# A change to a kernel

A Trainium2 kernel in Tile. Each change is traced through the code before it is run; then its result is given, and at the end why.

## The inputs

From the reference program:

~~~python
D_MODEL = 1024
BATCH = 1
SEQ = 512
DEPTH = 2
DEC_BATCH = 8
DEC_SEQ = 8
PAST_LEN = 4096
PAGE_SIZE = 128
N_MIXERS = 2
N_HGRN = (DEPTH + 1) // 2
N_S5 = DEPTH // 2
HG_HEAD_DIM = 128
HG_HEADS = D_MODEL // HG_HEAD_DIM
HG_QK_SCALE = HG_HEAD_DIM ** -0.5
CHUNK = 16
S5_GROUP = 16
S5_GROUPS = D_MODEL // S5_GROUP
S5_STATE = 64
D_FF = -(-8 * D_MODEL // (3 * 256)) * 256
PLE_DIM = 256
ALPHA = (2 * DEPTH) ** 0.25
BETA = (8 * DEPTH) ** -0.25
LN_EPS = 1e-5
RMS_EPS = 1e-6
kernel_name = 'hgrn2_s5_hybrid_decoder_step'
~~~

The reference program's inputs, by name, type and shape:

~~~text
x_prompt: float32 [1, 512, 1024]
x_sample: float32 [8, 8, 1024]
state_hgrn: float32 [1, 8, 8, 128, 128]
state_s5_re: float32 [1, 8, 64, 64]
state_s5_im: float32 [1, 8, 64, 64]
p_prompt: float32 [2, 1, 512, 256]
p_sample: float32 [2, 8, 8, 256]
hg_w_in: float32 [1, 1024, 4096]
hg_lower_bounds: float32 [1, 1024]
hg_gnorm_w: float32 [1, 128]
hg_w_out: float32 [1, 1024, 1024]
s5_a_re: float32 [1, 64, 64]
s5_a_im: float32 [1, 64, 64]
s5_b_re: float32 [1, 64, 64, 16]
s5_b_im: float32 [1, 64, 64, 16]
s5_c_re: float32 [1, 64, 16, 64]
s5_c_im: float32 [1, 64, 16, 64]
s5_d: float32 [1, 1024]
s5_log_step: float32 [1, 64]
s5_w_glu: float32 [1, 1024, 2048]
ln_mix_w: float32 [2, 1024]
ln_mix_b: float32 [2, 1024]
ffn_w_gate_up: float32 [2, 1024, 5632]
ffn_w_down: float32 [2, 2816, 1024]
ln_ffn_w: float32 [2, 1024]
ln_ffn_b: float32 [2, 1024]
ple_w_proj: float32 [2, 256, 1024]
ple_w_gate: float32 [2, 1024, 1024]
ple_norm_w: float32 [2, 1024]
~~~

## The kernel

This version passes the check below. Parts that the changes do not touch are left out, as marked.

~~~python
import math
from contextlib import ExitStack, contextmanager
import concourse.bass as bass
import concourse.tile as tile
from concourse import mybir
from concourse._compat import with_exitstack
FP32 = mybir.dt.float32
FP32R = mybir.dt.float32r
BF16 = mybir.dt.bfloat16
U32 = mybir.dt.uint32
ACT = mybir.ActivationFunctionType
OP = mybir.AluOpType
D = 1024
KD = D // 128
T = 576
NB = 288
NP = 512
H = 8
DFF = 2816
NF = DFF // 128
CHUNKS = [list(range(0, 8)), list(range(8, 16)), list(range(16, 22))]
ALPHA = 4.0 ** 0.25
QK = 128 ** -0.5
LN_EPS = 1e-5
RMS_EPS = 1e-6
NG = 64
BLOCKS = [[(0, 224), (512, 576)], [(224, 512)]]
KA = 28
R_W = 5
R_RAW = 2
LOAD_MM = 12
SPLIT_MM = 5
LOAD_S5 = 30
SPLIT_S5 = 14
SCAN_STEPS = 14
OCT = 7
ZFIRST = 4
LNEXP = "natural_log_exp_and_others"
# ... lines 39 to 74 left out
def ple_proj_order(i):
    return [("ple_w_proj", i, k, m * 128) for m in range(KD) for k in range(2)]
def ffn_order():
    out = []
    for c, fs in enumerate(CHUNKS):
        for j, f in enumerate(fs):
            out.append(("up", c, f))
            if j == 0 and c:
                out.append(("down", c - 1, None))
    out.append(("down", len(CHUNKS) - 1, None))
    return out
N_SLOTS = len(weight_order()) // 8
@with_exitstack
def hybrid_decoder_kernel(ctx: ExitStack, tc: tile.TileContext, a: dict):
    nc = tc.nc
    ctx.enter_context(tc.manual_schedule())
    const = ctx.enter_context(tc.tile_pool(name="const", bufs=1))
    xp = ctx.enter_context(tc.tile_pool(name="xp", bufs=1))
    wp = ctx.enter_context(tc.tile_pool(name="wp", bufs=1))
    psum = ctx.enter_context(tc.tile_pool(name="psum", bufs=1, space=bass.MemoryType.PSUM))
    def bank(tag, bufs):
        return psum.tile([128, 512], FP32, tag=tag, name=tag, bufs=bufs)
    def mm_bank():
        return bank("mm", 4)
    def tr_bank():
        return bank("tr", 2)
    cst = const.tile([128, 352], FP32, name="cst")
# ... lines 102 to 106 left out
    vec = const.tile([128, 11, KD], FP32, name="vec")
    nc.sync.dma_start(vec, a["vec"])
    eps = const.tile([128, 4], FP32, name="eps")
# ... lines 110 to 113 left out
    EPS_LN, EPS_RMS, ONE, ZERO = (eps[:, i:i + 1] for i in range(4))
    ones = {}
    for n in (128, 512, 1024):
        ones[n] = const.tile([128, 128], FP32, name=f"ones{n}")
        nc.vector.memset(ones[n], 1.0 / n)
    sgn = const.tile([128, 2], FP32, name="sgn")
# ... lines 120 to 123 left out
    SGN, NSG = sgn[:, 0:1], sgn[:, 1:2]
    xf_t = xp.tile([128, KD * T], FP32, name="xf")
    xf = xf_t.rearrange("p (b k c) -> p b k c", b=2, k=KD)
    xfh = xf_t.rearrange("p (k c) -> p k c", k=KD)
    XH, XL = {}, {}
    def block_tiles(kind, dtype, tiles, blk):
        tiles[blk] = XS[0].tile([128, KD, NB], dtype, tag=f"{kind}{blk}", name=f"{kind}{blk}")
        return tiles[blk]
    XS = []
    def act(out, in_, func, bias=None, scale=1.0):
        nc.scalar.activation(out, in_, func, bias=ZERO if bias is None else bias, scale=scale)
    def copy(out, in_):
        nc.scalar.activation(out, in_, ACT.Copy)
    def tt(out, x, y, op, eng=None):
        (eng or nc.vector).tensor_tensor(out, x, y, op=op)
    def stt(out, x, s, y, op0, op1):
        nc.vector.scalar_tensor_tensor(out, x, s, y, op0=op0, op1=op1)
    def f32(ap):
        return ap.bitcast(FP32)
    raw_t, hi_t, lo_t, owner = {}, {}, {}, {}
# ... lines 144 to 147 left out
    def w_dma():
        i = st["dma"]
        if i >= N_SLOTS:
            return
        st["dma"] += 1
        raw_t[i] = wp.tile([128, 1024], FP32, tag="wraw", name="wraw", bufs=R_RAW)
        st["queue"].dma_start(raw_t[i], a["w"][i])
        loaded[i] = st["t"]
    def w_conv(force=False):
# ... lines 157 to 167 left out
        pool, _, bufs, _ = rings[n]
# ... lines 169 to 172 left out
        hi_t[i] = pool.tile([128, 1024], FP32R, tag="whi" + n, name="whi", bufs=bufs)
        lo_t[i] = pool.tile([128, 1024], FP32R, tag="wlo" + n, name="wlo", bufs=bufs)
# ... lines 175 to 179 left out
    def passed(n):
        st["t"] += n
        w_conv()
    @contextmanager
    def more_weights(bufs, limit):
        with tc.tile_pool(name="wx", bufs=bufs) as pool:
            rings["ext"] = [pool, bufs, bufs, limit]
            yield
            assert pos["freed"] >= limit
            del rings["ext"]
    pos = {"i": 0, "freed": 0}
    def take(n):
        p = pos["i"]
        pos["i"] += n
        return p
    def w_ap(p, width=128):
        s, o = divmod(p, 8)
        while s not in hi_t:
            w_conv(True)
        return hi_t[s][:, o * 128:o * 128 + width], lo_t[s][:, o * 128:o * 128 + width]
    def free_to(p):
        while (pos["freed"] + 1) * 8 <= p:
            n = owner.pop(pos["freed"])
            pos["freed"] += 1
            rings[n][1] += 1
    def mm3(out, whi, wlo, rhi, rlo, start, stop):
        nc.tensor.matmul(out, whi, rhi, start=start, stop=False)
        nc.tensor.matmul(out, whi, rlo, start=False, stop=False)
        nc.tensor.matmul(out, wlo, rhi, start=False, stop=stop)
        passed(1)
    def unit(out, p, ks, rh, rl, blk, first=True, last=True):
        n = len(ks)
        for j, k in enumerate(ks):
            hi, lo = w_ap(p + j)
            mm3(out, hi, lo, rh(k, blk), rl(k, blk), first and j == 0, last and j == n - 1)
            yield
    later, tails, slow = [], {}, []
    def after(n, blk, fn):
        later.append([n, blk, fn])
    def tick():
        for it in list(later):
            it[0] -= 1
            if it[0] <= 0:
                later.remove(it)
                it[2]()
        for b in list(tails):
            step(tails[b])
    def settle(blk):
        for it in list(later):
            if it[1] == blk:
                later.remove(it)
                it[2]()
        if blk in tails:
            run(tails.pop(blk))
    def go(g):
        for n, _ in enumerate(g):
            if n % 2:
                tick()
    def run(g):
        for _ in g:
            pass
    def step(g, n=1):
        for _ in range(n):
            if next(g, StopIteration) is StopIteration:
                return False
        return True
    def cols(blk):
        return slice(blk * NB, blk * NB + NB)
    def x_hi(k, blk):
        return XH[blk][:, k, :]
    def x_lo(k, blk):
        return XL[blk][:, k, :]
    class LayerNorm:
        def __init__(self, pool, blk, w, b, permute):
            self.pool, self.blk, self.w, self.b, self.permute = pool, blk, w, b, permute
            self.cs = None
        def t(self, tag, bufs=2):
            return self.pool.tile([128, NB], FP32, tag=tag, name=tag, bufs=bufs)
        def y(self, m):
            return xf[:, self.blk, m, :]
# ... lines 260 to 273 left out
        def start(self):
            tails[self.blk] = self.tail()
            step(tails[self.blk])
# ... lines 277 to 327 left out
        def rest(self, m):
            hi = XH[self.blk][:, m, :]
            tt(XL[self.blk][:, m, :], self.y(m), f32(hi), OP.subtract, nc.gpsimd if m % 2 else None)
    def hgrn():
        es = ExitStack()
        hp = es.enter_context(tc.tile_pool(name="hp", bufs=1))
# ... lines 334 to 336 left out
        for l in (16, 32, 64, 128):
            segm[l] = hp.tile([128, T], BF16, name=f"seg{l}")
# ... lines 339 to 342 left out
        for i in range(2):
            t1 = hp.tile([128, 4, 128], FP32, name=f"att{i}")
            nc.gpsimd.memset(t1, 0.0)
            att_sb.append(t1)
            t2 = hp.tile([128, 64], FP32, name=f"ats{i}")
            nc.gpsimd.memset(t2, 0.0)
            ats_sb.append(t2)
        lbt = hp.tile([128, 5, KD], FP32, name="lbt")
# ... lines 351 to 357 left out
        def t576(tag, bufs=1):
            return hp.tile([128, T], FP32, tag=tag, name=tag, bufs=bufs)
        V = {}
        hd = {}
        def two_units(p, ks=range(KD)):
            pss = []
            for blk in range(2):
                ps = mm_bank()
                pss.append(ps)
                yield from unit(ps[:, :NB], p, list(ks), lambda k, b: xhih[:, k, cols(b)],
                                lambda k, b: xloh[:, k, cols(b)], blk)
            free_to(p + 8)
            hd["ps"] = pss
        def proj(h):
            if h % 2 == 0:
                p = take(16)
                V[h // 2] = hp.tile([128, 5, 256], FP32, tag="V", name="V", bufs=2)
# ... lines 375 to 390 left out
            L = t576("L")
# ... lines 392 to 402 left out
            qg = hp.tile([128, 2, T], FP32, tag="qg", name="qg", bufs=2)
# ... lines 404 to 412 left out
            KL = hp.tile([128, 768], FP32, tag="KL", name="KL")
# ... lines 414 to 425 left out
            QH, KH = t576("QH"), t576("KH")
            QL = hp.tile([128, 768], FP32, tag="QL", name="QL")
# ... lines 428 to 455 left out
            S0 = hp.tile([128, 8, 128], FP32, tag="S0", name="S0", bufs=2)
            nc.sync.dma_start(S0, a["s0"][h])
            d.update(KH=KH, QH=QH, KL=KL, QL=QL, K2=K2, Q2=Q2, E2=E2, gs=gs, S0=S0)
            yield
        def scan(h):
# ... lines 461 to 463 left out
            kT = hp.tile([128, 5, 128], FP32, tag="kT", name="kT")
# ... lines 465 to 492 left out
            S = hp.tile([128, 4, 128], FP32, tag="S", name="S")
            copy(S[:, 0, :], ps[:, 0:128])
            for j in range(1, 4):
                stt(S[:, j, :], S[:, j - 1, :], E2[:, j * 128 + 127:j * 128 + 128], ps[:, j * 128:j * 128 + 128],
                    OP.mult, OP.add)
            nc.sync.dma_start(a["hgp"][h], S[:, 3, :])
            vm = hp.tile([128, 8, 128], FP32, tag="vm", name="vm")
            nc.gpsimd.tensor_tensor(vm[64:128], Vh[64:128, 4:5, :].to_broadcast([64, 8, 128]),
# ... lines 501 to 519 left out
            So = hp.tile([128, 8, 128], FP32, tag="So", name="So")
            for half in range(2):
# ... lines 522 to 527 left out
                yield
            nc.sync.dma_start(a["hgs"][h], So)
            r = t576("r")
            for blk in range(2):
                ps = tr_bank()
                nc.tensor.matmul(ps[:, :NB], ones[128], sq[:, blk * NB:blk * NB + NB], start=True, stop=True)
                c = slice(blk * NB, blk * NB + NB)
                act(r[:, c], ps[:, :NB], ACT.Ln, bias=EPS_RMS)
            act(r, r, ACT.Exp, scale=-0.5)
# ... lines 537 to 544 left out
        for h in range(H):
            total = 88 if h % 2 == 0 else 48
            n = done = 0
            for _ in proj(h):
                n += 1
                while g is not None and done < (n - 8) * SCAN_STEPS / (total - 10):
                    step(g)
                    done += 1
            if g is not None:
                run(g)
            g = scan(h)
        xq.close()
        XS.append(ctx.enter_context(tc.tile_pool(name="xs", bufs=1, side="right")))
        for b in range(2):
# ... lines 559 to 563 left out
    def split_head(m):
        for b in range(2):
            n = 0
            for t0, t1 in BLOCKS[b]:
                o, c = xfh[:, m, t0:t1], slice(n, n + t1 - t0)
                n += t1 - t0
                copy(XH[b][:, m, c], o)
                tt(XL[b][:, m, c], o, f32(XH[b][:, m, c]), OP.subtract)
    def residual(m, blk, ps):
        y = xf[:, blk, m, :]
        stt(y, y, ALPHA, ps, OP.mult, OP.add)
    norm_pool = []
    def open_norm(w, b, permute):
        cm = tc.tile_pool(name="lnp", bufs=2, side="right")
        norm_pool.append(cm)
        pool = cm.__enter__()
        return [LayerNorm(pool, blk, w, b, permute) for blk in range(2)]
    def close_norm():
        norm_pool.pop().__exit__(None, None, None)
    def mix_out():
        es, g = hgrn()
        p0 = take(64)
        held = []
        for m in range(4):
            ps = mm_bank()
            held.append(ps)
            for _ in unit(ps[:, :NB], p0 + m * 8, list(range(7)), x_hi, x_lo, 0, last=False):
                step(g)
        run(g)
        es.close()
        ln = open_norm(1, 2, False)
        split_head(7)
        for blk in range(2):
            n = 0
            for t0, t1 in BLOCKS[blk]:
                for m in range(0, KD, 4):
                    nc.sync.dma_start(xf[:, blk, m:m + 4, n:n + t1 - t0], a["xt"][:, m:m + 4, t0:t1])
                n += t1 - t0
        with more_weights(4, (p0 + 64) // 8):
            for blk in range(2):
                for m in range(KD):
                    if blk == 0 and m < 4:
                        ps = held[m]
                        run(unit(ps[:, :NB], p0 + m * 8 + 7, [7], x_hi, x_lo, 0, first=False))
                    else:
                        ps = mm_bank()
                        go(unit(ps[:, :NB], p0 + m * 8, list(range(KD)), x_hi, x_lo, blk))
# ... lines 611 to 614 left out
    def ffn(i, first, background=None, before_norm=None):
        es = ExitStack()
        fp = es.enter_context(tc.tile_pool(name="fp", bufs=2))
        es2 = ExitStack()
        bg = iter(())
        hhi, hlo = {}, {}
        def h_hi(f, blk):
            return hhi[f][:, cols(blk)]
        def h_lo(f, blk):
            return hlo[f][:, cols(blk)]
        def act_units(f, blk, psg, psu):
            c = cols(blk)
            if blk == 0:
                hhi[f] = fp.tile([128, T], FP32R, tag="hhi", name="hhi", bufs=10)
                hlo[f] = fp.tile([128, T], FP32R, tag="hlo", name="hlo", bufs=10)
            s = fp.tile([128, NB], FP32, tag="fs", name="fs", bufs=2)
            act(s, psg[:, :NB], ACT.Silu)
            tt(s, s, psu[:, :NB], OP.mult)
            copy(hhi[f][:, c], s)
            tt(hlo[f][:, c], s, f32(hhi[f][:, c]), OP.subtract)
        order = ffn_order()
        n = 0
        while n < len(order):
            kind, c, f = order[n]
            if kind == "up":
                fs = [f]
                p = pos["i"]
                if n == 0:
                    fs = CHUNKS[0][:first]
                    n += first - 1
                    es2.enter_context(more_weights(2 * first - R_W, p // 8 + 2 * first))
                take(16 * len(fs))
                for blk in range(2):
# ... lines 648 to 651 left out
                    for j, ff in enumerate(fs):
# ... lines 653 to 657 left out
                        if blk == 1:
                            free_to(p + 16 * j + 16)
                        step(bg, 2)
                if len(fs) > 1:
                    es2.close()
                    if background:
                        bg = background(es2)
            else:
                ks = CHUNKS[c]
                nk = len(ks)
                p = take(nk * KD)
                if c < len(CHUNKS) - 1:
                    for m in range(KD):
                        for blk in range(2):
                            ps = mm_bank()
                            go(unit(ps[:, :NB], p + m * nk, ks, h_hi, h_lo, blk))
                            y = xf[:, blk, m, :]
                            if c == 0:
                                residual(m, blk, ps[:, :NB])
                            else:
                                tt(y, y, ps[:, :NB], OP.add)
                            step(bg, 2)
                        free_to(p + m * nk + nk)
                else:
                    split = before_norm() if before_norm else None
                    ln = open_norm(5 + 2 * i, 6 + 2 * i, i == 0)
                    for blk in range(2):
                        for m in range(KD):
                            ps = mm_bank()
                            go(unit(ps[:, :NB], p + m * nk, ks, h_hi, h_lo, blk))
                            if blk == 1:
                                free_to(p + m * nk + nk)
                            y = xf[:, blk, m, :]
                            tt(y, y, ps[:, :NB], OP.add)
                            ln[blk].added(m)
# ... lines 693 to 695 left out
            if n == len(order) - 3:
                run(bg)
                es2.close()
                es2.enter_context(more_weights(2, (pos["i"] + 16 * 2 + len(CHUNKS[-1]) * KD) // 8))
        es2.close()
        es.close()
    def embeddings(i, pool):
        raw, hi, lo = (pool.tile([128, 2, T], d, tag=n, name=n)
                       for n, d in (("praw", FP32), ("phi", FP32R), ("plo", FP32R)))
        nc.gpsimd.dma_start(raw, a["p"][i])
        def split():
            for k in range(2):
                copy(hi[:, k], raw[:, k])
                tt(lo[:, k], raw[:, k], f32(hi[:, k]), OP.subtract)
        return (hi, lo), split
    def ple_proj(pj, pin):
        hi, lo = pin
        p = take(16)
        for m in range(KD):
            for blk in range(2):
                ps = mm_bank()
                run(unit(ps[:, :NB], p + 2 * m, [0, 1], lambda k, b: hi[:, k, cols(b)],
                         lambda k, b: lo[:, k, cols(b)], blk))
                copy(pj[:, m, cols(blk)], ps[:, :NB])
                yield
            free_to(p + 2 * m + 2)
    def ple_gate(i, pj, pp, order, emit, second=None):
        p = take(64)
        qs = [None, None]
        def gated(m, blk, ps):
            s = pp.tile([128, NB], FP32, tag="ps", name="ps", bufs=2)
            act(s, ps[:, :NB], ACT.Sigmoid)
            e = pj[:, m, cols(blk)]
            tt(e, e, s, OP.mult)
            if m == 0:
                qs[blk] = pp.tile([128, NB], FP32, tag="pq", name="pq", bufs=2)
                act(qs[blk], e, ACT.Square)
            else:
                sq = pp.tile([128, NB], FP32, tag="psq", name="psq", bufs=1)
                act(sq, e, ACT.Square)
                tt(qs[blk], qs[blk], sq, OP.add)
        def finish(blk, light=False):
            ps = tr_bank()
            nc.tensor.matmul(ps[:, :NB], ones[1024], qs[blk], start=True, stop=True)
            r = pp.tile([128, NB], FP32, tag="pr", name="pr", bufs=1)
# ... lines 741 to 745 left out
            for m in range(KD):
                e = pj[:, m, cols(blk)]
                if light:
                    act(e, e, ACT.Identity, scale=vec[:, 9 + i, m:m + 1])
                    tt(e, e, r, OP.mult, nc.gpsimd)
                else:
                    stt(e, e, vec[:, 9 + i, m:m + 1], r, OP.mult, OP.mult)
                tt(xf[:, blk, m, :], xf[:, blk, m, :], e, OP.add, nc.gpsimd if light or m % 2 else None)
                emit(m, blk)
                if light or m % 4 == 3:
                    yield
        def start(blk, light=False):
            tails[blk] = finish(blk, light)
            step(tails[blk])
        for blk, m in order:
            if m == 0:
# ... lines 762 to 772 left out
                after(3, 2, lambda: start(0))
        return start
    zw_d = nc.dram_tensor("zw_scratch", (128, NG, 128), FP32).ap()
    mg_d = nc.dram_tensor("mg_scratch", (128, NG, 128), FP32).ap()
    cl_d = nc.dram_tensor("cl_scratch", (128, NG, 128), FP32).ap()
    wt_d = nc.dram_tensor("wt_scratch", (8 * NG, 128), FP32).ap()
    u_d = nc.dram_tensor("u_scratch", (2, NG, 16, 8, 36), FP32).ap()
    y_d = nc.dram_tensor("y_scratch", (2, NG, 16, 8, 36), FP32).ap()
    lam8 = const.tile([128, 2, NG], FP32, name="lam8")
    ZL = const.tile([128, NG, 10], FP32, name="zl")
    def s5_prep(es):
        sp = es.enter_context(tc.tile_pool(name="sp", bufs=1))
        return s5_prep_steps(sp)
    def s5_prep_steps(sp):
        def s64(name):
            return sp.tile([128, NG], FP32, name=name)
        par = sp.tile([128, 3, NG], FP32, name="par")
        nc.gpsimd.dma_start(par, a["s5p"])
        are, aim = par[:, 0], par[:, 1]
        V = nc.vector
# ... lines 793 to 799 left out
        MAGIC = 12582912.0
# ... lines 801 to 814 left out
        lr = sp.tile([128, 9, NG], FP32, name="lr")
        li = sp.tile([128, 9, NG], FP32, name="li")
# ... lines 817 to 851 left out
        for half, (x, y) in enumerate(((cr, ci), (ci, cr))):
            hs = slice(64 * half, 64 * half + 64)
            V.tensor_copy(cA[hs], x[hs])
            V.tensor_copy(cB[hs], y[hs])
# ... lines 856 to 858 left out
        wri = sp.tile([128, 8, NG], FP32, tag="big", name="wri", bufs=2)
# ... lines 860 to 868 left out
        wts = sp.tile([128, 4, 128], FP32, tag="big", name="wts", bufs=2)
# ... lines 870 to 872 left out
        zt = sp.tile([16, 112], FP32, name="zt")
        V.memset(zt, 0.0)
        for s in range(1, 8):
            nc.gpsimd.dma_start(mg_d[16 * s:16 * s + 16, :, 0:16 * s],
                                zt[:, None, 0:16 * s].to_broadcast([16, NG, 16 * s]))
        yield
        sd = sp.tile([128, 16], FP32, name="sd")
        nc.gpsimd.dma_start(sd, a["s5d"])
        bst = []
        for j in range(3):
            t = sp.tile([128, 5, 16], FP32, name=f"bst{j}")
            V.memset(t, 0.0)
            bst.append(t)
        kt = {}
        ld, cls = {}, {}
        def load(b):
            bc = sp.tile([128, 4, 4, 16], FP32, tag="bc", name="bc", bufs=2)
            nc.sync.dma_start(bc, a["s5bc"][:, b])
            wr = sp.tile([128, 4, 2, 64], FP32, tag="wr", name="wr", bufs=2)
            nc.sync.dma_start(wr, bass.AP(tensor=wt_d.tensor, offset=wt_d.offset + 4 * b * 128,
                                          ap=[[NG * 128, 8], [0, 16], [1, 512]]))
            bt = sp.tile([128, 4, 2, 64], FP32, tag="bT", name="bT", bufs=2)
            sbt = a["s5bt"]
            nc.sync.dma_start(bt, bass.AP(tensor=sbt.tensor, offset=sbt.offset + b * 512,
                                          ap=[[0, 8], [NG * 128, 16], [1, 512]]))
            ld[b] = bc, wr, bt
        def coeffs(b):
            bc, wr, bt = ld[b]
            g = slice(4 * b, 4 * b + 4)
            t = sp.tile([128, 4, 16], FP32, tag="bt", name="bt")
            bs = bst[b % 3]
# ... lines 904 to 906 left out
            cl = sp.tile([128, 4, 9, 16], FP32, tag="cl", name="cl", bufs=3)
            ct = sp.tile([128, 4, 9, 16], FP32, tag="big", name="ct", bufs=2)
            sh = [128, 4, 9, 16]
            for dst, x, y in ((cl, bc[:, 2], lr), (ct, bc[:, 3], li)):
                tt(dst, x[:, :, None, :].to_broadcast(sh),
                   y[:, :, g].rearrange("p t g -> p g t")[:, :, :, None].to_broadcast(sh), OP.mult)
            tt(cl, cl, ct, OP.add)
            nc.gpsimd.dma_start(cl_d[:, g, :].rearrange("p g (t c) -> p g t c", t=8), cl[:, :, 1:9, :])
            cls[b] = cl
        def inputs(b):
            bc, wr, bt = ld.pop(b)
            g = slice(4 * b, 4 * b + 4)
            zw = sp.tile([128, 4, 2, 64], FP32, tag="zw", name="zw", bufs=1)
            z2 = sp.tile([128, 4, 2, 64], FP32, tag="big", name="z2", bufs=2)
            tt(zw, wr[:, :, 0:1, :].to_broadcast([128, 4, 2, 64]), bt, OP.mult)
            tt(z2[:, :, 0], wr[:, :, 1], bt[:, :, 1], OP.mult)
            tt(z2[:, :, 1], wr[:, :, 1], bt[:, :, 0], OP.mult)
            tt(zw[:, :, 0], zw[:, :, 0], z2[:, :, 0], OP.subtract)
            stt(zw[:, :, 1], zw[:, :, 1], -1.0, z2[:, :, 1], OP.mult, OP.subtract)
            nc.gpsimd.dma_start(zw_d[:, g, :], zw.rearrange("p g r k -> p g (r k)"))
        def lag_kernels(b):
            cl = cls.pop(b)
            half, bb = divmod(b, 8)
            if bb == 0:
                kt[half] = sp.tile([128, 8, 128], FP32, name="kt", tag="kt", bufs=2)
            ps = tr_bank()
            bf = bst[b % 3].rearrange("p g c -> p (g c)")
            for j in range(4):
                nc.tensor.matmul(ps[32 * j:32 * j + 32, 0:128], bf[:, 16 * j:16 * j + 32],
                                 cl[:, j, 0:8, :].rearrange("p t c -> p (t c)"), start=True, stop=True)
            copy(kt[half][:, bb, :], ps[:, 0:128])
            stt(kt[half][:, bb, 0:16], idpat, sd[:, b:b + 1], kt[half][:, bb, 0:16], OP.mult, OP.add)
        def toeplitz(half, s, j):
            dst = mg_d[16 * s:16 * s + 16].rearrange("c (b j) k -> c b j k", j=4)
            nc.gpsimd.dma_start(dst[:, half * 8:half * 8 + 8, j, 16 * s:128],
                                kt[half][32 * j:32 * j + 16, :, 0:128 - 16 * s])
# ... lines 943 to 962 left out
            if len(todo) % 4 == 0:
                yield
    U, HS = {}, {}
    def chunk_tiles(kind, tiles, blk):
        t = block_tiles(kind, FP32, {}, blk)
        tiles[blk] = t.rearrange("p k c -> p (k c)").rearrange("p (g k) -> p g k", k=36)
    def s5_emit(m, blk):
        nc.sync.dma_start(u_d[blk, 8 * m:8 * m + 8].rearrange("g c s k -> (g c) (s k)"), xf[:, blk, m, :])
        if m == 5:
            chunk_tiles("xh", U, blk)
        if m in (5, 7):
            g = slice(0, 32) if m == 5 else slice(32, 64)
            for s in range(8):
                nc.sync.dma_start(U[blk][16 * s:16 * s + 16, g], u_d[blk, g, :, s, :].rearrange("g c k -> c g k"))
    def products(w, o, x):
        ps = mm_bank()
        xo = x[:, 8 * o:8 * o + 8, :].rearrange("p g k -> p (g k)")
        for j in range(8):
            c = slice(36 * j, min(36 * j + 64, NB))
            for r in (0, 64):
                nc.tensor.matmul(ps[r:r + 64, c], w[:, j, r:r + 64], xo[:, c], start=True, stop=True)
                passed(0.2)
        return ps[:, :NB].rearrange("p (g k) -> p g k", k=36)
    def octet(pool, src, o, tag, bufs, eng=None):
        t = pool.tile([128, 8, 128], FP32, tag=tag, name=tag, bufs=bufs)
        (eng or nc.sync).dma_start(t, src[:, 8 * o:8 * o + 8, :])
        return t
    def z_part(blk, o, zw):
        v = products(zw, o, U[blk])
        g = slice(8 * o, 8 * o + 8)
        if blk == 0:
            copy(HS[0][:, g, 1:KA], v[:, :, 0:KA - 1])
            copy(ZL[:, g, 0:9], v[:, :, KA - 1:36])
        else:
            copy(HS[1][:, g, 1:36], v[:, :, 0:35])
            copy(ZL[:, g, 9:10], v[:, :, 35:36])
    def lag_part(blk, o, mg):
        v = products(mg, o, U[blk])
        copy(U[blk][:, 8 * o:8 * o + 8, :], v)
    def out_part(blk, o, cl, y_tile):
        v = products(cl, o, HS[blk])
        y = U[blk][:, 8 * o:8 * o + 8, :]
        tt(y, y, v, OP.add)
        if o % 4 == 0:
            stage["y"] = y_tile()
        act(stage["y"][:, 8 * (o % 4):8 * (o % 4) + 8, :], y, ACT.Gelu_apprx_tanh)
        if o % 4 == 3:
            g = slice(8 * (o - 3), 8 * (o + 1))
            for t in range(8):
                nc.sync.dma_start(y_d[blk, g, :, t, :].rearrange("g c k -> c g k"),
                                    stage["y"][16 * t:16 * t + 16])
    stage = {}
    def y_load(blk, m, pool):
        yt = pool.tile([128, NB], FP32, tag="yt", name="yt", bufs=3)
        nc.sync.dma_start(yt, y_d[blk, 8 * m:8 * m + 8].rearrange("g c s k -> (g c) (s k)"))
        yield
        if m == 0:
            block_tiles("xh", FP32R, XH, blk)
            block_tiles("xl", FP32R, XL, blk)
        copy(XH[blk][:, m, :], yt)
        tt(XL[blk][:, m, :], yt, f32(XH[blk][:, m, :]), OP.subtract, nc.gpsimd if m % 2 else None)
    def chunk_state(j):
        return HS[0][:, :, j] if j < KA else HS[1][:, :, j - KA]
    def advance(out, hj, z, n=None, work=None):
        def b(t):
            return t if n is None else t[:, :, None].to_broadcast([128, NG, n])
        sh = [128, NG] if n is None else [128, NG, n]
        m, c = work or [const.tile(sh, FP32, tag=t, name=t, bufs=2) for t in ("am", "ac")]
        lrb, lib = b(lam8[:, 0]), b(lam8[:, 1])
        tt(m, hj, lrb, OP.mult)
        tt(c[0:64], hj[64:128], lib[64:128], OP.mult)
        tt(c[64:128], hj[0:64], lib[0:64], OP.mult)
        tt(m, m, z, OP.add)
        tt(out, m, c, OP.add)
    def chunk_scan(j0, j1):
        for j in range(j0, j1):
            advance(chunk_state(j + 1), chunk_state(j), ZL[:, :, 0] if j + 1 == KA else chunk_state(j + 1))
            yield
    def layer0_to_1():
        right = ExitStack()
        pins = []
        def before_norm():
            pool = right.enter_context(tc.tile_pool(name="p0", bufs=1, side="right"))
            pin, split = embeddings(0, pool)
            pins.append(pin)
            return split
        ffn(0, 4, s5_prep, before_norm)
        left = ExitStack()
        pp = left.enter_context(tc.tile_pool(name="pp0", bufs=1))
        pj = pp.tile([128, KD, T], FP32, name="pj")
        for _ in ple_proj(pj, pins[0]):
            tick()
        s5 = {}
        def second():
            right.close()
            st.update(queue=nc.gpsimd, load=LOAD_S5, limit=(pos["i"] + 16) // 8)
            zp = right.enter_context(tc.tile_pool(name="zp", bufs=1, side="right"))
            s5["zw"] = [octet(zp, zw_d, o, "zw", 8, nc.gpsimd) for o in range(8)]
            s5["zp"] = zp
            s5["pin"], split = embeddings(1, zp)
            after(24, 1, split)
        with more_weights(3, (pos["i"] + 64) // 8):
            start = ple_gate(0, pj, pp, [(b, m) for b in range(2) for m in range(KD)], s5_emit, second)
        st.update(lo=nc.gpsimd, split=SPLIT_S5)
        def octets(pool, bufs, uses, aside=()):
            ring = []
            def load():
                n = len(ring)
                if n < len(uses):
                    src, o = uses[n]
                    ring.append(octet(pool, src, o, "oct", bufs, nc.gpsimd if n in aside else None))
            for _ in range(bufs):
                load()
            for n, (_, o) in enumerate(uses):
                yield o, ring[n]
                load()
        def eights(src):
            return [(src, o) for o in range(8)]
        op = right.enter_context(tc.tile_pool(name="op", bufs=1, side="right"))
        ring = octets(op, OCT, eights(mg_d) + eights(cl_d), [OCT])
        first = next(ring)
        settle(0)
        for b in range(2):
            chunk_tiles("xl", HS, b)
        nc.vector.memset(HS[0][:, :, 0:1], 0.0)
        for o in range(8):
            z_part(0, o, s5["zw"][o])
            if o == 1:
                start(1, True)
            elif o > 1:
                step(tails[1], 2)
        settle(1)
        run(chunk_scan(1, KA))
        lag_part(0, *first)
        for _ in range(OCT - 1):
            lag_part(0, *next(ring))
        st.update(limit=N_SLOTS)
        left.close()
        pj1 = left.enter_context(tc.tile_pool(name="pp1", bufs=1)).tile([128, KD, T], FP32, name="pj1")
        work = ExitStack()
        wk = work.enter_context(tc.tile_pool(name="wk", bufs=1))
        ytags = ["praw", "phi"]
        def y_tile():
            t = s5["zp"].tile([128, 32, 36], FP32, tag=ytags[0], name="yo")
            ytags.reverse()
            return t
        def samples(tag, n=1):
            t = s5["zp"].tile([128, n, NG, 8], FP32, tag=tag, name="sm")
            return [t[:, i] for i in range(n)]
        h0, = samples("praw")
        nc.gpsimd.dma_start(h0, a["h0"])
        nc.vector.tensor_scalar(HS[0][:, :, KA:36], h0, NSG, None, op0=OP.mult)
        proj = ple_proj(pj1, s5["pin"])
        step(proj, 10)
        for _ in range(8 - OCT):
            lag_part(0, *next(ring))
        run(proj)
        for o in range(ZFIRST):
            z_part(1, o, s5["zw"][o])
        y_loads = [[y_load(b, m, wk) for m in range(KD)] for b in range(2)]
        for o in range(8):
            out_part(0, *next(ring), y_tile)
            if o == 6:
                for m in range(3):
                    step(y_loads[0][m])
        run(ring)
        so, tmp = samples("plo", 2)
        advance(so, HS[0][:, :, KA:36], ZL[:, :, 1:9], 8, (so, tmp))
        nc.vector.tensor_scalar(so, so, NSG, None, op0=OP.mult)
        nc.gpsimd.dma_start(a["s5s"], so)
        scan = chunk_scan(KA, 63)
        def y_in(b, m):
            run(y_loads[b][m])
            if m < 5:
                step(y_loads[b][m + 3])
        for o in range(ZFIRST, 8):
            z_part(1, o, s5["zw"][o])
            y_in(0, o - ZFIRST)
        right.close()
        late = work.enter_context(tc.tile_pool(name="late", bufs=1))
        ring = octets(late, 4, eights(mg_d) + eights(cl_d))
        first = next(ring)
        def y_tile():
            return late.tile([128, 32, 36], FP32, tag="yo", name="yo", bufs=2)
        for m in range(8 - ZFIRST, KD):
            y_in(0, m)
            step(scan)
        po = wk.tile([128, NG], FP32, name="po")
        def last_states():
            yield from scan
            advance(po, chunk_state(63), ZL[:, :, 9])
            nc.vector.tensor_scalar(po, po, NSG, None, op0=OP.mult)
            nc.gpsimd.dma_start(a["s5o"], po)
            yield
        tails["scan"] = last_states()
        ln = open_norm(3, 4, False)
        gp = work.enter_context(tc.tile_pool(name="gp", bufs=1))
        p0 = take(128)
        with more_weights(3, (p0 + 128) // 8):
            for blk, m in [(b, m) for h in (0, 4) for b in range(2) for m in range(h, h + 4)]:
                p = p0 + 16 * m
                if (blk, m) == (0, 3):
                    settle("scan")
                    st.update(queue=nc.sync, lo=nc.vector, load=LOAD_MM, split=SPLIT_MM)
                    for _ in range(8):
                        out_part(1, *next(ring), y_tile)
                    run(ring)
                    for y in y_loads[1][:3]:
                        step(y)
                pss = []
                for n in range(2):
                    pss.append(mm_bank())
                    g = unit(pss[n][:, :NB], p + 8 * n, list(range(KD)), x_hi, x_lo, blk)
                    if (blk, m) == (0, 0):
                        for k, _ in enumerate(g):
                            if k % 2:
                                lag_part(1, *(first or next(ring)))
                                first = None
                                tick()
                                tick()
                    else:
                        go(g)
                psv, psg = pss
                if blk == 1:
                    free_to(p + 16)
                if (blk, m) == (0, 3):
                    for n in range(KD):
                        y_in(1, n)
                s = gp.tile([128, NB], FP32, tag="gs", name="gs", bufs=3)
                act(s, psg[:, :NB], ACT.Sigmoid)
                tt(s, s, psv[:, :NB], OP.mult)
                residual(m, blk, s)
                ln[blk].added(m)
        work.close()
        return left, pj1
    def y_emit(m, blk):
        nc.sync.dma_start(a["y"][:, m, blk * NB:blk * NB + NB], xf[:, blk, m, :])
    xq = ExitStack()
    xqp = xq.enter_context(tc.tile_pool(name="xq", bufs=1, side="right"))
    xhih = xqp.tile([128, KD, T], FP32R, name="xhi")
    xloh = xqp.tile([128, KD, T], FP32R, name="xlo")
    for k in range(KD):
        nc.sync.dma_start(xfh[:, k, :], a["xt"][:, k, :])
        if k == 3:
            for _ in range(R_RAW):
# ... lines 1208 to 1219 left out
    pp = left.enter_context(tc.tile_pool(name="pp2", bufs=1))
# ... lines 1221 to 1224 left out
    settle(1)
    left.close()
_OUTS = [
    ("y", (128, KD, T)),
    ("hgp", (H, 128, 128)),
    ("hgs", (H, 128, 8, 128)),
    ("s5o", (128, NG)),
    ("s5s", (128, NG, 8)),
]
def _order():
    return [t for b in BLOCKS for t0, t1 in b for t in range(t0, t1)]
def _layout(i):
    import numpy as np
    def arr(n):
        return np.asarray(i[n])
    c = np.ascontiguousarray
    z = {}
    order = weight_order()
    w = np.empty((N_SLOTS, 128, 8, 128), np.float32)
    src = {n: arr(n) for n in ("hg_w_in", "hg_w_out", "s5_w_glu", "ffn_w_gate_up", "ffn_w_down", "ple_w_proj",
                               "ple_w_gate")}
    for j, (n, l, k, col) in enumerate(order):
        w[j // 8, :, j % 8, :] = src[n][l, k * 128:k * 128 + 128, col:col + 128]
    z["w"] = w.reshape(N_SLOTS, 128, 1024)
    def tokens(p, s):
        return np.concatenate([p.reshape(NP, -1), s.reshape(64, -1)], 0)
    def feat(x):
        return x.T.reshape(-1, 128, T).transpose(1, 0, 2)
    def perm(x):
        sh = x.shape[:-1]
        return x[..., _order()].reshape(*sh, 2, 36, 8).swapaxes(-1, -2).reshape(*sh, T)
    z["xt"] = c(feat(tokens(arr("x_prompt"), arr("x_sample"))))
    pp, ps = arr("p_prompt"), arr("p_sample")
    z["p"] = c(np.stack([perm(feat(tokens(pp[l], ps[l]))) for l in range(2)]))
    def cols(v):
        return v.reshape(KD, 128).T
    vs = [arr("hg_lower_bounds")[0]]
    for n in ("ln_mix", "ln_ffn"):
        for l in range(2):
            vs += [arr(n + "_w")[l], arr(n + "_b")[l]]
    vs += [arr("ple_norm_w")[0], arr("ple_norm_w")[1]]
    z["vec"] = c(np.stack([cols(v) for v in vs], 1))
    cst = np.zeros((128, 352), np.float32)
    cst[:, 0:128] = np.eye(128)
    q = np.arange(128)
    for b in range(8):
        cst[64 + 8 * b:72 + 8 * b, 128 + b] = 1.0
    for p in range(128):
        if p % 32 < 16:
            cst[p, 136 + p % 32] = 1.0
    cst[:, 152] = arr("hg_gnorm_w")[0]
    cst[:, 160:288] = q[:, None] <= q[None, :]
    s, t = np.arange(64)[:, None], np.arange(64)[None, :]
    cst[64:, 288:352] = (s // 8 == t // 8) & (s <= t)
    z["cst"] = cst
    z["s0"] = c(arr("state_hgrn")[0].transpose(1, 2, 0, 3))
    def rip(re, im):
        return np.concatenate([re, im], 0)
    are, aim = arr("s5_a_re")[0].T, arr("s5_a_im")[0].T
    ls = np.broadcast_to(arr("s5_log_step")[0][None, :], (64, NG))
    z["s5p"] = c(np.stack([rip(x, x) for x in (are, aim, ls)], 1))
    br, bi = (arr(n)[0].transpose(1, 0, 2) for n in ("s5_b_re", "s5_b_im"))
    cr, ci = (arr(n)[0].transpose(2, 0, 1) for n in ("s5_c_re", "s5_c_im"))
    bc = np.stack([rip(br, bi), rip(bi, br), rip(cr, ci), rip(ci, cr)], 1)
    z["s5bc"] = c(bc.reshape(128, 4, 16, 4, 16).transpose(0, 2, 1, 3, 4))
    z["s5bt"] = c(np.stack([arr(n)[0].transpose(2, 0, 1) for n in ("s5_b_re", "s5_b_im")], 2))
    d = arr("s5_d")[0].reshape(16, 4, 16)
    sd = np.zeros((4, 32, 16), np.float32)
    sd[:, :16, :] = d.transpose(1, 2, 0)
    z["s5d"] = c(sd.reshape(128, 16))
    z["h0"] = c(rip(*(arr(n)[0].transpose(2, 1, 0) for n in ("state_s5_re", "state_s5_im"))))
    return z
def _unlayout(r):
    import numpy as np
    y = np.empty((T, D), np.float32)
    y[_order()] = np.asarray(r["y"]).reshape(128, KD, 2, 8, 36).transpose(2, 4, 3, 1, 0).reshape(T, D)
    c = np.ascontiguousarray
    hgs = np.asarray(r["hgs"]).transpose(2, 0, 1, 3)
    o, s = np.asarray(r["s5o"]), np.asarray(r["s5s"])
    return (c(y[:NP])[None], c(y[NP:]).reshape(8, 8, D), c(r["hgp"])[None, None],
            c(o[:64].T)[None, None], c(o[64:].T)[None, None],
            c(hgs)[None], c(s[:64].transpose(2, 1, 0))[None], c(s[64:].transpose(2, 1, 0))[None])
def kernel(**inputs):
    import numpy as np
    import concourse.bacc as bacc
    from concourse.bass_utils import run_bass_kernel_spmd
# ... lines 1311 to 1313 left out
    for n, v in ins.items():
        aps[n] = nc.dram_tensor(f"in_{n}_dram", v.shape, mybir.dt.from_np(v.dtype), kind="ExternalInput").ap()
        arrays[f"in_{n}_dram"] = v
    for n, shape in _OUTS:
        aps[n] = nc.dram_tensor(f"out_{n}_dram", shape, FP32, kind="ExternalOutput").ap()
# ... lines 1319 to 1323 left out
~~~

## The check

Each version is built for the chip and then run in the instruction-level simulator with its race detector on. The run must end, and the outputs must be finite and agree with the reference within bounds. A version can fail by a data race, a semaphore race, a deadlock, NaN or inf, wrong values, a read of memory that it has not written, or a refusal by the build. The simulator fills memory that was never written with NaN and refuses most reads of bytes that still belong to an earlier tile. Tile gives a tile its slot at its first write; tiles of one tag take their slots in the order in which the code first writes them, while other ready work may be reordered; a deadlock over slots is found when the kernel is built.

## Change 1, to the kernel above

~~~diff
--- before.py
+++ after.py
@@ -776,8 +776,8 @@
     mg_d = nc.dram_tensor("mg_scratch", (128, NG, 128), FP32).ap()
     cl_d = nc.dram_tensor("cl_scratch", (128, NG, 128), FP32).ap()
     wt_d = nc.dram_tensor("wt_scratch", (8 * NG, 128), FP32).ap()
-    u_d = nc.dram_tensor("u_scratch", (2, NG, 16, 8, 36), FP32).ap()
-    y_d = nc.dram_tensor("y_scratch", (2, NG, 16, 8, 36), FP32).ap()
+    u_d = nc.dram_tensor("u_scratch", (2, KD, 8, 16, 8, 36), FP32).ap()
+    y_d = nc.dram_tensor("y_scratch", (2, KD, 8, 16, 8, 36), FP32).ap()
     lam8 = const.tile([128, 2, NG], FP32, name="lam8")
     ZL = const.tile([128, NG, 10], FP32, name="zl")
     def s5_prep(es):
@@ -966,14 +966,18 @@
     def chunk_tiles(kind, tiles, blk):
         t = block_tiles(kind, FP32, {}, blk)
         tiles[blk] = t.rearrange("p k c -> p (k c)").rearrange("p (g k) -> p g k", k=36)
+    def feature_rows(scratch):
+        return scratch.rearrange("s c g k -> (c g) s k")
+    def step_rows(scratch):
+        return scratch.rearrange("s c g k -> (s c) (g k)")
     def s5_emit(m, blk):
-        nc.sync.dma_start(u_d[blk, 8 * m:8 * m + 8].rearrange("g c s k -> (g c) (s k)"), xf[:, blk, m, :])
-        if m == 5:
+        nc.sync.dma_start(feature_rows(u_d[blk, m]), xf[:, blk, m, :].rearrange("p (s k) -> p s k", k=36))
+        if m == 2:
             chunk_tiles("xh", U, blk)
-        if m in (5, 7):
-            g = slice(0, 32) if m == 5 else slice(32, 64)
-            for s in range(8):
-                nc.sync.dma_start(U[blk][16 * s:16 * s + 16, g], u_d[blk, g, :, s, :].rearrange("g c k -> c g k"))
+        for n in range(KD) if m == KD - 1 else ():
+            u_load(n, blk)
+    def u_load(m, blk):
+        nc.sync.dma_start(U[blk][:, 8 * m:8 * m + 8, :].rearrange("p g k -> p (g k)"), step_rows(u_d[blk, m]))
     def products(w, o, x):
         ps = mm_bank()
         xo = x[:, 8 * o:8 * o + 8, :].rearrange("p g k -> p (g k)")
@@ -999,28 +1003,23 @@
     def lag_part(blk, o, mg):
         v = products(mg, o, U[blk])
         copy(U[blk][:, 8 * o:8 * o + 8, :], v)
-    def out_part(blk, o, cl, y_tile):
+    def out_part(blk, o, cl, pool):
         v = products(cl, o, HS[blk])
         y = U[blk][:, 8 * o:8 * o + 8, :]
         tt(y, y, v, OP.add)
-        if o % 4 == 0:
-            stage["y"] = y_tile()
-        act(stage["y"][:, 8 * (o % 4):8 * (o % 4) + 8, :], y, ACT.Gelu_apprx_tanh)
-        if o % 4 == 3:
-            g = slice(8 * (o - 3), 8 * (o + 1))
-            for t in range(8):
-                nc.sync.dma_start(y_d[blk, g, :, t, :].rearrange("g c k -> c g k"),
-                                    stage["y"][16 * t:16 * t + 16])
-    stage = {}
+        t = pool.tile([128, 8, 36], FP32, tag="yo", name="yo", bufs=3)
+        act(t, y, ACT.Gelu_apprx_tanh)
+        nc.sync.dma_start(step_rows(y_d[blk, o]), t.rearrange("p g k -> p (g k)"))
     def y_load(blk, m, pool):
         yt = pool.tile([128, NB], FP32, tag="yt", name="yt", bufs=3)
-        nc.sync.dma_start(yt, y_d[blk, 8 * m:8 * m + 8].rearrange("g c s k -> (g c) (s k)"))
+        nc.sync.dma_start(yt.rearrange("p (s k) -> p s k", k=36), feature_rows(y_d[blk, m]))
         yield
         if m == 0:
             block_tiles("xh", FP32R, XH, blk)
             block_tiles("xl", FP32R, XL, blk)
         copy(XH[blk][:, m, :], yt)
         tt(XL[blk][:, m, :], yt, f32(XH[blk][:, m, :]), OP.subtract, nc.gpsimd if m % 2 else None)
+        yield
     def chunk_state(j):
         return HS[0][:, :, j] if j < KA else HS[1][:, :, j - KA]
     def advance(out, hj, z, n=None, work=None):
@@ -1101,11 +1100,6 @@
         pj1 = left.enter_context(tc.tile_pool(name="pp1", bufs=1)).tile([128, KD, T], FP32, name="pj1")
         work = ExitStack()
         wk = work.enter_context(tc.tile_pool(name="wk", bufs=1))
-        ytags = ["praw", "phi"]
-        def y_tile():
-            t = s5["zp"].tile([128, 32, 36], FP32, tag=ytags[0], name="yo")
-            ytags.reverse()
-            return t
         def samples(tag, n=1):
             t = s5["zp"].tile([128, n, NG, 8], FP32, tag=tag, name="sm")
             return [t[:, i] for i in range(n)]
@@ -1120,32 +1114,29 @@
         for o in range(ZFIRST):
             z_part(1, o, s5["zw"][o])
         y_loads = [[y_load(b, m, wk) for m in range(KD)] for b in range(2)]
+        def y_step(b, o):
+            if 0 <= o - 4 < KD:
+                step(y_loads[b][o - 4])
+            if 0 <= o - 2 < KD:
+                step(y_loads[b][o - 2])
         for o in range(8):
-            out_part(0, *next(ring), y_tile)
-            if o == 6:
-                for m in range(3):
-                    step(y_loads[0][m])
+            out_part(0, *next(ring), wk)
+            y_step(0, o)
         run(ring)
         so, tmp = samples("plo", 2)
         advance(so, HS[0][:, :, KA:36], ZL[:, :, 1:9], 8, (so, tmp))
         nc.vector.tensor_scalar(so, so, NSG, None, op0=OP.mult)
         nc.gpsimd.dma_start(a["s5s"], so)
         scan = chunk_scan(KA, 63)
-        def y_in(b, m):
-            run(y_loads[b][m])
-            if m < 5:
-                step(y_loads[b][m + 3])
         for o in range(ZFIRST, 8):
             z_part(1, o, s5["zw"][o])
-            y_in(0, o - ZFIRST)
+            y_step(0, 8 + o - ZFIRST)
         right.close()
         late = work.enter_context(tc.tile_pool(name="late", bufs=1))
         ring = octets(late, 4, eights(mg_d) + eights(cl_d))
         first = next(ring)
-        def y_tile():
-            return late.tile([128, 32, 36], FP32, tag="yo", name="yo", bufs=2)
-        for m in range(8 - ZFIRST, KD):
-            y_in(0, m)
+        for n in range(16 - ZFIRST, KD + 4):
+            y_step(0, n)
             step(scan)
         po = wk.tile([128, NG], FP32, name="po")
         def last_states():
@@ -1164,11 +1155,10 @@
                 if (blk, m) == (0, 3):
                     settle("scan")
                     st.update(queue=nc.sync, lo=nc.vector, load=LOAD_MM, split=SPLIT_MM)
-                    for _ in range(8):
-                        out_part(1, *next(ring), y_tile)
+                    for n in range(8):
+                        out_part(1, *next(ring), wk)
+                        y_step(1, n)
                     run(ring)
-                    for y in y_loads[1][:3]:
-                        step(y)
                 pss = []
                 for n in range(2):
                     pss.append(mm_bank())
@@ -1186,8 +1176,8 @@
                 if blk == 1:
                     free_to(p + 16)
                 if (blk, m) == (0, 3):
-                    for n in range(KD):
-                        y_in(1, n)
+                    for n in range(8, KD + 4):
+                        y_step(1, n)
                 s = gp.tile([128, NB], FP32, tag="gs", name="gs", bufs=3)
                 act(s, psg[:, :NB], ACT.Sigmoid)
                 tt(s, s, psv[:, :NB], OP.mult)
@@ -1233,6 +1223,8 @@
 ]
 def _order():
     return [t for b in BLOCKS for t0, t1 in b for t in range(t0, t1)]
+def _features():
+    return [128 * m + 16 * g + c for m in range(KD) for c in range(16) for g in range(8)]
 def _layout(i):
     import numpy as np
     def arr(n):
@@ -1243,6 +1235,12 @@
     w = np.empty((N_SLOTS, 128, 8, 128), np.float32)
     src = {n: arr(n) for n in ("hg_w_in", "hg_w_out", "s5_w_glu", "ffn_w_gate_up", "ffn_w_down", "ple_w_proj",
                                "ple_w_gate")}
+    ft = _features()
+    for n in ("hg_w_in", "s5_w_glu", "ffn_w_gate_up", "ple_w_gate"):
+        src[n] = src[n][:, ft, :]
+    for n in ("hg_w_out", "ffn_w_down", "ple_w_proj", "ple_w_gate"):
+        src[n] = src[n][:, :, ft]
+    src["s5_w_glu"] = src["s5_w_glu"][:, :, ft + [D + f for f in ft]]
     for j, (n, l, k, col) in enumerate(order):
         w[j // 8, :, j % 8, :] = src[n][l, k * 128:k * 128 + 128, col:col + 128]
     z["w"] = w.reshape(N_SLOTS, 128, 1024)
@@ -1253,7 +1251,7 @@
     def perm(x):
         sh = x.shape[:-1]
         return x[..., _order()].reshape(*sh, 2, 36, 8).swapaxes(-1, -2).reshape(*sh, T)
-    z["xt"] = c(feat(tokens(arr("x_prompt"), arr("x_sample"))))
+    z["xt"] = c(feat(tokens(arr("x_prompt"), arr("x_sample"))[:, ft]))
     pp, ps = arr("p_prompt"), arr("p_sample")
     z["p"] = c(np.stack([perm(feat(tokens(pp[l], ps[l]))) for l in range(2)]))
     def cols(v):
@@ -1261,8 +1259,8 @@
     vs = [arr("hg_lower_bounds")[0]]
     for n in ("ln_mix", "ln_ffn"):
         for l in range(2):
-            vs += [arr(n + "_w")[l], arr(n + "_b")[l]]
-    vs += [arr("ple_norm_w")[0], arr("ple_norm_w")[1]]
+            vs += [arr(n + "_w")[l][ft], arr(n + "_b")[l][ft]]
+    vs += [arr("ple_norm_w")[0][ft], arr("ple_norm_w")[1][ft]]
     z["vec"] = c(np.stack([cols(v) for v in vs], 1))
     cst = np.zeros((128, 352), np.float32)
     cst[:, 0:128] = np.eye(128)
@@ -1297,7 +1295,8 @@
 def _unlayout(r):
     import numpy as np
     y = np.empty((T, D), np.float32)
-    y[_order()] = np.asarray(r["y"]).reshape(128, KD, 2, 8, 36).transpose(2, 4, 3, 1, 0).reshape(T, D)
+    rows = np.asarray(r["y"]).reshape(128, KD, 2, 8, 36).transpose(2, 4, 3, 1, 0).reshape(T, D)
+    y[np.ix_(_order(), _features())] = rows
     c = np.ascontiguousarray
     hgs = np.asarray(r["hgs"]).transpose(2, 0, 1, 3)
     o, s = np.asarray(r["s5o"]), np.asarray(r["s5s"])
~~~

### Trace

1. The diff in order.
 - `u_d` and `y_d` become (2, KD, 8, 16, 8, 36): DRAM scratch with indices blk, m, s, c, g, k.
 - New views `feature_rows` and `step_rows`; `s5_emit` writes `u_d[blk, m]`; `chunk_tiles("xh", U, blk)` moves from m == 5 to m == 2; `u_load` fills U after m == 7.
 - `out_part` takes a pool, writes a `yo` tile (bufs=3) and stores it once per octet; `stage` goes.
 - `y_load` reads through `feature_rows` and gains a final `yield`.
 - `y_tile` and `ytags` go; `y_step` replaces `y_in`, and is called inside the `out_part` loops for blk 0 and blk 1. Tags touched: `yo`, `yt`, `xh0`, `xl0`, `xh1`, `xl1`, and `praw` and `phi`, which the y tiles leave.
 - The trailing loop becomes `range(16 - ZFIRST, KD + 4)`.
 - `_features`, `_layout` and `_unlayout` permute the features on the host.

2. Scratch views. `u_d[blk, m]` is [8, 16, 8, 36] with strides 4608, 288, 36, 1. `feature_rows` merges (c g): c stride 288 = 8 * 36, so the merge is 128 rows of step 36, then s of step 4608, then 36 contiguous elements. `step_rows` merges (s c): s stride 4608 = 16 * 288, giving 128 rows of 288 contiguous elements. U then holds, at partition 16s + c, group 8m + g, chunk k, as the old load `U[blk][16 * s:16 * s + 16, g]` did. The SBUF sides keep the partition in dim 0. Legal and consistent.

3. Host order. Position 128m + 8c + g holds feature 128m + 16g + c, which matches partition c*8 + g. Do the weights agree? Rows of `hg_w_in`, `s5_w_glu`, `ffn_w_gate_up` and `ple_w_gate` are permuted because their input is x or y. Columns of `hg_w_out`, `ffn_w_down`, `ple_w_proj` and `ple_w_gate` are permuted because their output lands on x. `s5_w_glu` gets both column halves through `ft + [D + f for f in ft]`. `ple_w_proj` rows (PLE_DIM) stay, as does `p`. `hg_lower_bounds` stays, since head features are not permuted. The norm vectors are permuted, and `np.ix_(_order(), _features())` undoes it on output. No mismatch.

4. `s5_emit`. For blk 0, `chunk_tiles` at m == 2 only calls tile(); the first write is `u_load(0, blk)` at m == 7. The u loads read rows that the eight emit DMAs on the same queue wrote. The Trainium skill says two DMAs on one queue are not ordered for a read of written bytes, and that the completion semaphore orders them; Tile tracks the dependence on `u_d` and emits it. All gate matmuls reading the old XH[0] are issued before `start(0)` can complete its sum. Closed as far as printed (`ple_gate` is partly left out).

5. `yo` in `out_part`. Each tile is 288 * 4 = 1152 bytes, three of them 3456 bytes in `wk`, while `late` loses 2 * 4608. The `wk` total is not formed here. The fourth `yo` waits for the store of the first, which waits for its `act`. Nothing circular there.

6. `y_load` steps for blk 0. Trips of `for o in range(8)`: `out_part(0, *next(ring), wk)` then `y_step(0, o)`.
 - o = 0, 1: o - 2 is negative, nothing.
 - o = 2: `step(y_loads[0][0])` issues the load of `y_d[0, 0]`, stored at o = 0.
 - o = 3: load 1.
 - o = 4: o - 4 = 0, so `step(y_loads[0][0])` runs its second part, then load 2 is issued.
 The second part at m == 0 is `block_tiles("xh", FP32R, XH, blk)`, `block_tiles("xl", FP32R, XL, blk)`, `copy(XH[blk][:, m, :], yt)` and the subtract into XL[0].

7. Which slot does that new XH[0] take? `block_tiles` uses `tag=f"{kind}{blk}"` in `XS[0]`, a pool opened with `bufs=1`. Its tag `xh0` is held by U[0], from `chunk_tiles("xh", U, blk)`; tag `xl0` is held by HS[0], from `chunk_tiles("xl", HS, b)`. Is U[0] finished at o = 4? No: `out_part(0, 5..7)` still does `y = U[blk][:, 8 * o:8 * o + 8, :]`, `tt(y, y, v, OP.add)` and `act(t, y, ACT.Gelu_apprx_tanh)`. HS[0] is still read by `products(cl, o, HS[blk])` for o = 5..7 and afterwards by `advance(so, HS[0][:, :, KA:36], ...)`.

8. Can the copy simply run later? A tile's release depends on all its accessors. The copy into XH[0] therefore waits for the Gelu ACTIVATEs of o = 5, 6 and 7. Those are issued on ScalarE after the copy, since `tc.manual_schedule()` wraps the kernel and the code interleaves by hand with `step` and `tick`. The Trainium skill states that the ScalarE queue is strict FIFO, so the copy at the head blocks the ACTIVATEs that it waits for. That is a cycle on one engine. The XL[0] subtract on VectorE waits for HS[0], whose later readers include VectorE's own `advance(so, ...)`: a second cycle.

9. Would reordering open it? If the scheduler moved the waiting copy behind o = 5..7, the data flow itself has no cycle: octets 5..7 need `yo`, octet and bank slots, none of which needs XH. The outcome thus rests on `manual_schedule` keeping the written order, which its name and the hand interleaving indicate. The old code avoided the issue: inside the loop it only took `step(y_loads[0][m])` for m < 3, which stops at the first `yield` after the DMA, and `y_in` ran after the last `out_part` and after `advance(so, ...)`.

10. Block 1 repeats the pattern: `y_step(1, 4)` writes XH[1] and XL[1] while `out_part(1, 5..7)` uses U[1] and HS[1]. Same cycle, met later.

11. Remaining places. `y_step(0, 8..11)` finishes loads 6, 7 and copies 4..7; for blk 1, `range(8, 12)` does likewise. All eight loads and copies occur. `range(16 - ZFIRST, KD + 4)` is range(12, 12), empty, so four `step(scan)` calls vanish, yet `last_states` does `yield from scan`, which covers the whole scan. `yt` bufs=3: at o = 4 tiles 0, 1, 2 are live, and tile 3 is first written at o = 5 after copy 1; no further cycle. The Gelu output reaches `y_d[0, m]` before its load by tracked dependence.

12. Weighing. The layout and DRAM reshaping close. The fault met first is the premature reuse of `xh0` and `xl0` at o = 4, a wait on accessors queued behind it. It is expected to surface as a deadlock over slots found at build; the only doubt is whether the schedule would move the copies back. Block 1 ranks second with the same cause.

Verdict before the run: it deadlocks (chance of passing: 7 in 100).

### Result

The version deadlocked.

~~~text
DeadlockException: Deadlock detected!
Tile xh0_10797 (needed by I-10799, InstActivation from kernel.py::136) is waiting for a slot of tag 'xh0' (without tag= or offset=, a tile's tag is its name) of pool 'xs' (bufs=1); all of that tag's slots are held by xh0_9610.
Tile mm_10909 (needed by I-10910, InstMatmult from kernel.py::987) is waiting for a slot of tag 'mm' (without tag= or offset=, a tile's tag is its name) of pool 'psum' (bufs=4); all of that tag's slots are held by mm_10803, mm_10828, mm_10853, mm_10886.
If the tiles on a line above must be live at the same time, raise bufs= for their tag or give some of them another tag.
  line 1318, in kernel: with tile.TileContext(nc) as tc:
~~~

## Trying a fix

Steps 6 to 8 found it: `xh0_10797` is the new `XH[0]` of `y_step(0, 4)`, its `InstActivation` the first copy, and `xh0_9610` is `U[0]`. The `mm` line, with four banks held, is likely a consequence. Step 10 gives block 1's twin; both need delayed copies.

~~~diff
--- before.py
+++ after.py
@@ -1116,8 +1116,8 @@
         y_loads = [[y_load(b, m, wk) for m in range(KD)] for b in range(2)]
         def y_step(b, o):
-            if 0 <= o - 4 < KD:
-                step(y_loads[b][o - 4])
-            if 0 <= o - 2 < KD:
-                step(y_loads[b][o - 2])
+            if 0 <= o - 8 < KD:
+                step(y_loads[b][o - 8])
+            if 0 <= o - 5 < KD:
+                step(y_loads[b][o - 5])
         for o in range(8):
             out_part(0, *next(ring), wk)
@@ -1136,5 +1136,5 @@
         ring = octets(late, 4, eights(mg_d) + eights(cl_d))
         first = next(ring)
-        for n in range(16 - ZFIRST, KD + 4):
+        for n in range(16 - ZFIRST, KD + 8):
             y_step(0, n)
             step(scan)
@@ -1177,5 +1177,5 @@
                     free_to(p + 16)
                 if (blk, m) == (0, 3):
-                    for n in range(8, KD + 4):
+                    for n in range(8, KD + 8):
                         y_step(1, n)
                 s = gp.tile([128, NB], FP32, tag="gs", name="gs", bufs=3)
~~~

Trips 5 to 7 now only load three `yt` tiles, matching `bufs=3`; trip 8 copies tile 0 before loading tile 3. Every copy follows the last `out_part` of its block, and for block 0 also `advance(so, ...)`. Both ranges reach 15, so all eight copies occur. The remaining risk is a second fault hidden by the deadlock, or space: `yo` adds 3456 bytes to `wk` while `zp` and `op` are open. That risk looks small. Chance of passing: 88 in 100.

The patched version passed the check.

The run confirms that putting the copies after the loops lets the build finish and the check pass; the patched version was not run on a chip. The patch cures the fault for the check. It gives up the overlap of the copies with the `out_part` loops, and loads trail by five octets instead of two. Scratch layout and stores stay as changed. Block 1's hunk was not tested alone, and the `mm` reading stays likely.

## Why change 1 failed

The deciding rule is inferred from the code, and the message and the passing patch bear it out: the slot of a bufs=1 tag is free only after the last accessor of the tile that holds it, and each engine keeps the written order under `tc.manual_schedule()`. Before the change block 0's `out_part` loop resumed only the first three `y_load`s, each to its first `yield`, before any write to XH or XL; block 1's loop resumed none, and `y_in` came after the last `out_part` of the block.

On a chip. The build stops while the instructions are being ordered, so no program exists and nothing reaches a chip.

The trace in hindsight. The forecast of a deadlock was right, and by the true cause: steps 6 to 8 decided it.

The result settles the doubt of step 9: the copy was not moved behind octets 5 to 7.

Step 11's count holds when it is redone: load 6 is issued by `y_step(0, 8)`, load 7 by `y_step(0, 9)`, and copies 4..7 are written by `y_step(0, 8)` to `y_step(0, 11)`.

Step 4 rested in part on left-out lines of `ple_gate`, and step 5 formed no total for `wk`. Steps 8 and 9 inferred the meaning of `manual_schedule`. Block 1's cycle in step 10 was not run by itself; the patched version moves its copies out of the loop too.

To carry over. When a generator's later step first writes a tile that reuses a bufs=1 tag, and its steps are moved into a loop, check that every remaining use of the old tile is written before that step.
